# Rescheduling of the activation-side sums, high halves and low halves for the fast products in the merge blocks

A Trainium2 kernel in raw Bass, reviewed for correctness before it was run.

## The reference

~~~python
import jax, jax.numpy as jnp
from jax import lax
import numpy as np
D_MODEL = 2048
BATCH = 1
SEQ = 256
DEPTH = 1
CHUNK = 64
Q_BLOCK = 128
N_MEM = 256
EPS = 1e-6
MLA_HEADS = 16
Q_LORA_RANK = 512
KV_LORA_RANK = 512
QK_NOPE_DIM = 128
QK_ROPE_DIM = 64
V_HEAD_DIM = 128
ROPE_BASE = 10000.0
MLA_WIDTH = MLA_HEADS * V_HEAD_DIM
MLSTM_HEADS = 8
MLSTM_QK_DIM = 128
MLSTM_V_DIM = 256
MLSTM_CONV = 4
MLSTM_QK_WIDTH = MLSTM_HEADS * MLSTM_QK_DIM
MLSTM_V_WIDTH = MLSTM_HEADS * MLSTM_V_DIM
CROSS_HEADS = 4
CROSS_HEAD_DIM = 128
CROSS_WIDTH = CROSS_HEADS * CROSS_HEAD_DIM
D_FF = 5632
FFN_CONV = 3
IN_SPLITS = (Q_LORA_RANK, KV_LORA_RANK, QK_ROPE_DIM,
             MLSTM_QK_WIDTH, MLSTM_QK_WIDTH, MLSTM_V_WIDTH, MLSTM_HEADS, MLSTM_HEADS, MLSTM_V_WIDTH,
             D_MODEL, D_MODEL)
IN_WIDTH = (Q_LORA_RANK + KV_LORA_RANK + QK_ROPE_DIM + 2 * MLSTM_QK_WIDTH + MLSTM_V_WIDTH
            + 2 * MLSTM_HEADS + MLSTM_V_WIDTH + 2 * D_MODEL)
kernel_name = "hybrid_mla_mlstm_gated_streaming_layer"
def rms_norm(x, g):
    xf = x.astype(jnp.float32)
    y = xf * lax.rsqrt(jnp.mean(xf * xf, axis=-1, keepdims=True) + EPS)
    return (y * g.astype(jnp.float32)).astype(x.dtype)
def causal_dwconv(x, w):
    k_width, s = w.shape[0], x.shape[1]
    xp = jnp.pad(x, ((0, 0), (k_width - 1, 0), (0, 0)))
    return sum(xp[:, j:j + s] * w[j] for j in range(k_width))
def rope_tables(positions):
    inv_freq = ROPE_BASE ** (-jnp.arange(0, QK_ROPE_DIM, 2, dtype=jnp.float32) / QK_ROPE_DIM)
    ang = positions.astype(jnp.float32)[..., None] * inv_freq
    return jnp.cos(ang), jnp.sin(ang)
def apply_rope(x, cos, sin):
    half = x.shape[-1] // 2
    x1, x2 = x[..., :half], x[..., half:]
    return jnp.concatenate([x1 * cos - x2 * sin, x2 * cos + x1 * sin], axis=-1).astype(x.dtype)
def mla_attention(z_qa, z_kv, z_kpe, cos, sin, g_qa, w_qb, g_kva, w_kvb,
                  g_qn_nope, g_qn_pe, g_kn_nope, g_kn_pe):
    b, s, _ = z_qa.shape
    q = (rms_norm(z_qa, g_qa) @ w_qb).reshape(b, s, MLA_HEADS, QK_NOPE_DIM + QK_ROPE_DIM)
    kv = (rms_norm(z_kv, g_kva) @ w_kvb).reshape(b, s, MLA_HEADS, QK_NOPE_DIM + V_HEAD_DIM)
    q_nope = rms_norm(q[..., :QK_NOPE_DIM], g_qn_nope)
    q_pe = apply_rope(rms_norm(q[..., QK_NOPE_DIM:], g_qn_pe), cos[:, :, None], sin[:, :, None])
    k_nope = rms_norm(kv[..., :QK_NOPE_DIM], g_kn_nope)
    v = kv[..., QK_NOPE_DIM:]
    k_pe = apply_rope(rms_norm(z_kpe, g_kn_pe), cos, sin)
    scale = (QK_NOPE_DIM + QK_ROPE_DIM) ** -0.5
    outs = []
    for j in range(s // Q_BLOCK):
        q0, q1 = j * Q_BLOCK, (j + 1) * Q_BLOCK
        k_end = q1
        sc = (jnp.einsum('bqhd,bkhd->bhqk', q_nope[:, q0:q1], k_nope[:, :k_end])
              + jnp.einsum('bqhr,bkr->bhqk', q_pe[:, q0:q1], k_pe[:, :k_end])).astype(jnp.float32) * scale
        q_chunk = (q0 + jnp.arange(Q_BLOCK)) // CHUNK
        k_chunk = jnp.arange(k_end) // CHUNK
        sc = jnp.where(k_chunk[None, :] <= q_chunk[:, None], sc, -jnp.inf)
        p = jax.nn.softmax(sc, axis=-1).astype(v.dtype)
        outs.append(jnp.einsum('bhqk,bkhd->bqhd', p, v[:, :k_end]))
    return jnp.concatenate(outs, axis=1).reshape(b, s, MLA_WIDTH)
def mlstm(zq, zk, zv, zi, zf, zo, conv_qk, b_if, g_hnorm):
    b, s, _ = zq.shape
    h_, dk, dv, l_ = MLSTM_HEADS, MLSTM_QK_DIM, MLSTM_V_DIM, CHUNK
    nc = s // l_
    qk = jax.nn.silu(causal_dwconv(jnp.concatenate([zq, zk], axis=-1), conv_qk))
    def to_chunks(t, d):
        return t.astype(jnp.float32).reshape(b, nc, l_, h_, d).transpose(1, 0, 3, 2, 4)
    q = to_chunks(qk[..., :MLSTM_QK_WIDTH], dk) * (dk ** -0.5)
    k = to_chunks(qk[..., MLSTM_QK_WIDTH:], dk)
    v = to_chunks(zv, dv)
    gates = (jnp.concatenate([zi, zf], axis=-1) + b_if).astype(jnp.float32)
    def gate_chunks(t):
        return t.reshape(b, nc, l_, h_).transpose(1, 0, 3, 2)
    log_i = gate_chunks(gates[..., :h_])
    bcum = jnp.cumsum(gate_chunks(jax.nn.log_sigmoid(gates[..., h_:])), axis=-1)
    causal = jnp.tril(jnp.ones((l_, l_), dtype=bool))
    def step(carry, inp):
        c_mat, n_vec, m = carry
        qc, kc, vc, bc, ic = inp
        logw = jnp.where(causal, bc[..., :, None] - bc[..., None, :] + ic[..., None, :], -jnp.inf)
        inter = bc + m[..., None]
        m_t = jnp.maximum(inter, jnp.max(logw, axis=-1))
        w_intra = jnp.exp(logw - m_t[..., None])
        w_inter = jnp.exp(inter - m_t)
        sc = jnp.einsum('bhtd,bhsd->bhts', qc, kc) * w_intra
        num = w_inter[..., None] * jnp.einsum('bhtd,bhde->bhte', qc, c_mat) + jnp.einsum('bhts,bhse->bhte', sc, vc)
        den = w_inter * jnp.einsum('bhtd,bhd->bht', qc, n_vec) + jnp.sum(sc, axis=-1)
        h = num / jnp.maximum(jnp.abs(den), jnp.exp(-m_t))[..., None]
        b_last = bc[..., -1]
        logu = b_last[..., None] - bc + ic
        m_new = jnp.maximum(b_last + m, jnp.max(logu, axis=-1))
        decay = jnp.exp(b_last + m - m_new)
        u = jnp.exp(logu - m_new[..., None])
        c_mat = decay[..., None, None] * c_mat + jnp.einsum('bhs,bhsd,bhse->bhde', u, kc, vc)
        n_vec = decay[..., None] * n_vec + jnp.einsum('bhs,bhsd->bhd', u, kc)
        return (c_mat, n_vec, m_new), h
    init = (jnp.zeros((b, h_, dk, dv), jnp.float32), jnp.zeros((b, h_, dk), jnp.float32),
            jnp.zeros((b, h_), jnp.float32))
    _, h = lax.scan(step, init, (q, k, v, bcum, log_i))
    h = h.transpose(1, 0, 3, 2, 4).reshape(b, s, h_, dv)
    h = rms_norm(h, g_hnorm).reshape(b, s, MLSTM_V_WIDTH).astype(zq.dtype)
    return h * jax.nn.sigmoid(zo)
def cross_attend(u, mm, wq_c, wk_c, wv_c, g_cq, g_ck, wo_c):
    b, s, _ = u.shape
    n_mem = mm.shape[1]
    q = rms_norm((u @ wq_c).reshape(b, s, CROSS_HEADS, CROSS_HEAD_DIM), g_cq)
    k = rms_norm((mm @ wk_c).reshape(b, n_mem, CROSS_HEADS, CROSS_HEAD_DIM), g_ck)
    v = (mm @ wv_c).reshape(b, n_mem, CROSS_HEADS, CROSS_HEAD_DIM)
    sc = jnp.einsum('bqhd,bkhd->bhqk', q, k).astype(jnp.float32) * (CROSS_HEAD_DIM ** -0.5)
    p = jax.nn.softmax(sc, axis=-1).astype(v.dtype)
    o = jnp.einsum('bhqk,bkhd->bqhd', p, v).reshape(b, s, CROSS_WIDTH)
    return o @ wo_c
def conv_glu_ffn(u, w_up, conv_ffn, b_conv_ffn, w_down):
    h = causal_dwconv(u @ w_up, conv_ffn) + b_conv_ffn
    return (jax.nn.silu(h[..., :D_FF]) * h[..., D_FF:]) @ w_down
def hybrid_layer(x, mem, cos, sin, g_mix, w_in, g_qa, w_qb, g_kva, w_kvb, g_qn_nope, g_qn_pe,
                 g_kn_nope, g_kn_pe, conv_qk, b_if, g_hnorm, p_a, p_b, w_out, g_cross, g_mem,
                 wq_c, wk_c, wv_c, g_cq, g_ck, wo_c, g_ffn, w_up, conv_ffn, b_conv_ffn, w_down):
    split_points = [int(p) for p in np.cumsum(IN_SPLITS)[:-1]]
    z = rms_norm(x, g_mix) @ w_in
    z_qa, z_kv, z_kpe, zq, zk, zv, zi, zf, zo, gate_a, gate_b = jnp.split(z, split_points, axis=-1)
    y_a = mla_attention(z_qa, z_kv, z_kpe, cos, sin, g_qa, w_qb, g_kva, w_kvb,
                        g_qn_nope, g_qn_pe, g_kn_nope, g_kn_pe)
    y_b = mlstm(zq, zk, zv, zi, zf, zo, conv_qk, b_if, g_hnorm)
    merged = jax.nn.sigmoid(gate_a) * (y_a @ p_a) + jax.nn.sigmoid(gate_b) * (y_b @ p_b)
    x = x + merged @ w_out
    x = x + cross_attend(rms_norm(x, g_cross), rms_norm(mem, g_mem), wq_c, wk_c, wv_c, g_cq, g_ck, wo_c)
    x = x + conv_glu_ffn(rms_norm(x, g_ffn), w_up, conv_ffn, b_conv_ffn, w_down)
    return x
def setup_inputs(seed: int = 0) -> dict:
    key = jax.random.key(seed)
    ks = iter(jax.random.split(key, 64))
    f32 = jnp.float32
    def w(shape, fan_in):
        return jax.random.normal(next(ks), (DEPTH,) + shape, f32) * (fan_in ** -0.5)
    def gain(shape):
        return 1.0 + 0.05 * jax.random.normal(next(ks), (DEPTH,) + shape, f32)
    x = jax.random.normal(next(ks), (BATCH, SEQ, D_MODEL), f32)
    mem = jax.random.normal(next(ks), (BATCH, N_MEM, D_MODEL), f32)
    offset = jax.random.randint(next(ks), (BATCH, 1), 0, 4096, dtype=jnp.int32)
    positions = (offset + jnp.arange(SEQ, dtype=jnp.int32)[None, :]).astype(jnp.int32)
    b_i = 0.1 * jax.random.normal(next(ks), (DEPTH, MLSTM_HEADS), f32)
    b_f = jnp.linspace(3.0, 6.0, MLSTM_HEADS, dtype=f32)[None, :] + 0.1 * jax.random.normal(next(ks), (DEPTH, MLSTM_HEADS), f32)
    return {
        "x": x,
        "mem": mem,
        "positions": positions,
        "g_mix": gain((D_MODEL,)),
        "w_in": w((D_MODEL, IN_WIDTH), D_MODEL),
        "g_qa": gain((Q_LORA_RANK,)),
        "w_qb": w((Q_LORA_RANK, MLA_HEADS * (QK_NOPE_DIM + QK_ROPE_DIM)), Q_LORA_RANK),
        "g_kva": gain((KV_LORA_RANK,)),
        "w_kvb": w((KV_LORA_RANK, MLA_HEADS * (QK_NOPE_DIM + V_HEAD_DIM)), KV_LORA_RANK),
        "g_qn_nope": gain((QK_NOPE_DIM,)),
        "g_qn_pe": gain((QK_ROPE_DIM,)),
        "g_kn_nope": gain((QK_NOPE_DIM,)),
        "g_kn_pe": gain((QK_ROPE_DIM,)),
        "conv_qk": w((MLSTM_CONV, 2 * MLSTM_QK_WIDTH), MLSTM_CONV),
        "b_if": jnp.concatenate([b_i, b_f], axis=-1),
        "g_hnorm": gain((MLSTM_HEADS, MLSTM_V_DIM)),
        "p_a": w((MLA_WIDTH, D_MODEL), MLA_WIDTH),
        "p_b": w((MLSTM_V_WIDTH, D_MODEL), MLSTM_V_WIDTH),
        "w_out": w((D_MODEL, D_MODEL), D_MODEL),
        "g_cross": gain((D_MODEL,)),
        "g_mem": gain((D_MODEL,)),
        "wq_c": w((D_MODEL, CROSS_WIDTH), D_MODEL),
        "wk_c": w((D_MODEL, CROSS_WIDTH), D_MODEL),
        "wv_c": w((D_MODEL, CROSS_WIDTH), D_MODEL),
        "g_cq": gain((CROSS_HEAD_DIM,)),
        "g_ck": gain((CROSS_HEAD_DIM,)),
        "wo_c": w((CROSS_WIDTH, D_MODEL), CROSS_WIDTH),
        "g_ffn": gain((D_MODEL,)),
        "w_up": w((D_MODEL, 2 * D_FF), D_MODEL),
        "conv_ffn": w((FFN_CONV, 2 * D_FF), FFN_CONV),
        "b_conv_ffn": 0.01 * jax.random.normal(next(ks), (DEPTH, 2 * D_FF), f32),
        "w_down": w((D_FF, D_MODEL), D_FF),
    }
def reference(x, mem, positions, g_mix, w_in, g_qa, w_qb, g_kva, w_kvb, g_qn_nope, g_qn_pe,
              g_kn_nope, g_kn_pe, conv_qk, b_if, g_hnorm, p_a, p_b, w_out, g_cross, g_mem,
              wq_c, wk_c, wv_c, g_cq, g_ck, wo_c, g_ffn, w_up, conv_ffn, b_conv_ffn, w_down):
    cos, sin = rope_tables(positions)
    for l in range(DEPTH):
        x = hybrid_layer(x, mem, cos, sin, g_mix[l], w_in[l], g_qa[l], w_qb[l], g_kva[l], w_kvb[l],
                         g_qn_nope[l], g_qn_pe[l], g_kn_nope[l], g_kn_pe[l], conv_qk[l], b_if[l],
                         g_hnorm[l], p_a[l], p_b[l], w_out[l], g_cross[l], g_mem[l], wq_c[l], wk_c[l],
                         wv_c[l], g_cq[l], g_ck[l], wo_c[l], g_ffn[l], w_up[l], conv_ffn[l],
                         b_conv_ffn[l], w_down[l])
    return x
_drawn_inputs = setup_inputs
def setup_inputs(seed=0):
    import zlib
    import numpy as np
    out = dict(_drawn_inputs(seed))
    spreads = {}
    factors = {'g_qa': 8.0,
     'g_kva': 8.0,
     'g_qn_nope': 8.0,
     'g_qn_pe': 8.0,
     'g_kn_nope': 8.0,
     'g_kn_pe': 8.0,
     'g_hnorm': 3.684,
     'g_cross': 8.0,
     'g_mem': 7.056,
     'g_cq': 8.0,
     'g_ck': 8.0,
     'b_conv_ffn': 54.561,
     'g_ffn': 8.0}
    for name, (base, spread) in spreads.items():
        noise = np.random.default_rng([zlib.crc32(name.encode()), seed]).standard_normal(out[name].shape)
        drawn = base * np.exp(spread * noise) if base else spread * noise
        out[name] = __import__('jax').numpy.asarray(drawn.astype(out[name].dtype))
    for name, factor in factors.items():
        out[name] = (out[name] * factor).astype(out[name].dtype)
    return out
~~~

## The kernel before

This version passed the check below.

Parts that the change does not touch are left out, as marked.

~~~python
import math
import numpy as np
from contextlib import ExitStack
import concourse.bass as bass
from concourse import mybir
F32 = mybir.dt.float32
F32R = mybir.dt.float32r
BF16 = mybir.dt.bfloat16
I32 = mybir.dt.int32
ALU = mybir.AluOpType
ACT = mybir.ActivationFunctionType
AX_X = mybir.AxisListType.X
P = 128
D = 2048
T = 256
TT = T // P
KC = D // P
HALF_ROOT = math.sqrt(0.5)
EPS = 1e-6
LORA = 512
LC = LORA // P
MLA_HEADS = 16
PAIRS = MLA_HEADS // 2
NOPE, ROPE = 128, 64
ROPE_BASE = 10000.0
MLA_SCALE = float(NOPE + ROPE) ** -0.5
ML_HEADS, ML_DK, ML_DV = 8, 128, 256
ML_SCALE = float(ML_DK) ** -0.5
CROSS_HEADS = 4
CROSS_SCALE = 128.0 ** -0.5
D_FF = 5632
FC = D_FF // P
CHUNK = 64
BLK = 512
NBLK = D // BLK
KPB = KC // 2
SLOTS = 4
N_NARROW = 2
G_QA = 0
G_NARROW = G_QA + KPB
G_KV = G_NARROW + N_NARROW
G_QK = G_KV + KPB
G_MLA = G_QK + KPB
MLA_PER = 2 + 2 + KPB
G_ML = G_MLA + PAIRS * MLA_PER
G_MERGE = G_ML + NBLK * KPB
MBLOCKS = 7
MFORM = ({2: 0, 6: 1}, {2: 0, 4: 2, 6: 1}, {2: 3, 6: 4}, {2: 3, 4: 5, 6: 4}) + ({3: 6, 6: 7},) * 3
MFAST = [sorted(forms) for forms in MFORM]
MFIRST = [sum(len(at) for at in MFAST[:b]) for b in range(MBLOCKS + 1)]
MSUMS = MFIRST[MBLOCKS]
MFORMS = 8
G_GB = G_MERGE + MBLOCKS * 2 * KPB
G_WOUT = G_GB + KPB
FORM_AT = {(0, 1): 1, (0, 2): 2, (0, 5): 3, (2, 1): 4, (2, 2): 5, (2, 5): 6, (4, 2): 7}
MG_BANK = (2, 0, 4, 0)
G_WOUTS = [G_WOUT, G_WOUT + KPB]
G_WIDE = G_WOUT + 2 * KPB
WFAST = (4, 6)
WSUMS = MSUMS + len(WFAST)
WFORMS = MFORMS + len(WFAST)
WMAIN, WEXTRA = (2, 3, 6, 7), (0, 1, 4, 5)
X1_BANK = (2, 0, 0, 2)
G_CK = G_WIDE + 2 * KPB
G_CQ = G_CK + KPB
G_CV = G_CQ + KPB
G_WO = G_CV + KPB
G_UP = G_WO + NBLK * 2
UP_ITER = D_FF // BLK
UP_PER = 2 * KPB
G_DOWN = G_UP + UP_ITER * UP_PER
QN = FC // 2
FAST_AT = ((4, 7, 10, 13, 15, 17, 19), (3, 5, 7, 9, 11, 13, 15, 17, 19))
FORMS = max(len(at) for at in FAST_AT)
def _order(at):
    fast = [2 * i for i in range(1, len(at) + 1)]
    plain = [q for q in range(QN) if q not in fast]
    return [fast.pop(0) if p in at else plain.pop(0) for p in range(QN)]
ORDER = [_order(at) for at in FAST_AT]
FAST = [(j, p, ORDER[j][p] // 2 - 1) for j in range(2) for p in FAST_AT[j]]
G_END = G_DOWN + FC * 2
N5, N7, N6, N3 = (slice(i * P, (i + 1) * P) for i in range(4))
COLS = {}
_at = 0
for _name, _n in (("g_mem", KC), ("g_cross", KC), ("g_ffn", KC), ("g_qa", LC), ("g_kva", LC),
                  ("g_hnorm", KC), ("g_qn_nope", 1), ("g_kn_nope", 1), ("g_qn_pe", 1), ("g_kn_pe", 1),
                  ("g_qn_swap", 1), ("g_cq", 1), ("g_ck", 1), ("inv_freq", 1), ("b_i", 1), ("b_f", 1),
                  ("conv_qk", 64), ("conv_ffn", 2 * FC * 4), ("eps", 1)):
    COLS[_name] = _at
    _at += _n
NCOLS = _at
class Pos:
    def __init__(self, base, j=0, per=0):
        self.base, self.j, self.per = base, j, per
    def n(self, c):
        return self.base + c if self.per == 0 else self.per * self.j + (self.base + c)
    def slot(self, c):
        return (self.base + c) % SLOTS
    def landed(self, c):
        uses = (self.base + c) // SLOTS + 1
        pieces = 32 if (self.base + c) % SLOTS == 0 else 16
        return 16 * uses + pieces if self.per == 0 else (16 * self.per // SLOTS) * self.j + (16 * uses + pieces)
def build(nc, x, x_t, mem, mem_by_feature, positions, cols_d, mats_d, stream, out):
    ctx = ExitStack()
    with ctx:
        def sb(name, shape, dt=F32):
            return ctx.enter_context(nc.sbuf_tensor(name, shape, dt))
        made = {}
        def sem(name):
            if name not in made:
                made[name] = ctx.enter_context(nc.semaphore(name))
            return made[name]
        def region(name, nbytes, *plans):
            res = {}
            for plan in plans:
                with ExitStack() as s:
                    for tname, shape, dt in plan:
                        res[tname] = s.enter_context(nc.sbuf_tensor(tname, shape, dt))
            ctx.enter_context(nc.sbuf_tensor(name, [P, nbytes // 4], F32))
            return res
        cols = sb("cols", [P, NCOLS])
        mats = sb("mats", [P, 5 * P])
        ident, rot = mats[:, 0:P], mats[:, P:2 * P]
        mean_nope, mean_pe, tri = mats[:, 2 * P:3 * P], mats[:, 3 * P:4 * P], mats[:, 4 * P:5 * P]
        tiny = sb("tiny", [P, 64])
        a_tok = sb("a_tok", [P, TT, 8])
        e_tok = sb("e_tok", [P, TT, 8])
        nr = region("n_rc", 8192, [("n_hi_c", [P, 2, BLK], F32R), ("n_sum_c", [P, 2, BLK], F32)],
                    [("n_pad_c", [P, 2, BLK], F32), ("n_lo_c", [P, 2, BLK], F32R)],
                    [("wn_hi", [P, 2, BLK], F32R), ("wn_sum", [P, 2, BLK], F32)],
                    [("wn_pad_c", [P, 2, BLK], F32), ("wn_lo", [P, 2, BLK], F32R)])
        n_hi_c, n_sum_c, n_lo_c = nr["n_hi_c"], nr["n_sum_c"], nr["n_lo_c"]
        wn_hi, wn_sum, wn_lo = nr["wn_hi"], nr["wn_sum"], nr["wn_lo"]
        w_raw = sb("w_raw", [P, SLOTS, 1024])
        w_hi = sb("w_hi", [P, SLOTS, 1024], F32R)
        w_lo = sb("w_lo", [P, SLOTS, 1024], F32R)
        ur = region("u_ru", KC * 2 * T * 4, [("u", [P, KC, 2, T], F32R)],
                    [("u_hi", [P, 4, BLK], F32R), ("h_hi_b", [P, 12, 2, T], F32R)],
                    [("wu_pad", [P, 4096], F32), ("wu_sum", [P, 4, BLK], F32), ("wu_hi", [P, 4, BLK], F32R)],
                    [("wu_pad2", [P, 4096], F32), ("wu_lo", [P, 4, BLK], F32R)])
        wu_sum, wu_hi, wu_lo = (ur[n] for n in ("wu_sum", "wu_hi", "wu_lo"))
        u, u_hi, h_hi_b = (ur[n] for n in ("u", "u_hi", "h_hi_b"))
        rb = region("rb_rc", 2 * 32768,
                    [("y_a", [P, KC, 2, T], F32R), ("y_b", [P, KC, 2, T], F32R)],
# ... lines 145 to 215 left out
        ps = ctx.enter_context(nc.psum_tensor("ps", [P, 8, BLK], F32))
        GEMM, ATT = 0, 4
        LAT_T = (GEMM + 2, ATT + 2)
        STORES = [(bank, (bank % 4) // 2, (2 * (bank // 4) + bank % 2) * BLK) for bank in range(4, 8)]
# ... lines 220 to 259 left out
        MEM_AT = {1: {1: 0, 3: 1, 5: 2, 7: 3}, 2: {0: 4, 1: 5, 3: 6, 5: 7}}
# ... lines 261 to 802 left out
        def _(act):
# ... lines 804 to 1032 left out
                if j:
                    act.wait_ge(sem("ml_scored"), j)
                act.activation(k_st[:], qk[:, 2 * j + ML_HEADS:2 * j + ML_HEADS + 2, :], ACT.Copy
                               ).then_inc(sem("kv_staged"), 1)
            def exponentials(j):
                act.wait_ge(sem("ml_arg"), 4 * j + 4)
                for i in range(2):
                    act.activation(w_ml[:, i, :], w_ml[:, i, :], ACT.Exp).then_inc(sem("ml_w"), 1)
            def stage_v(j):
                act.activation(v_st[:], v_aug[:, :, 2 * j:2 * j + 2, :], ACT.Copy).then_inc(sem("kv_staged"), 1)
            def mlstm_pass(pos, j, bank):
                split(pos, 0)
                for i in range(2):
                    act.wait_ge(sem("ml_formed"), 6 * j + (i + 5))
                    act.activation(w_ml_hi[:, i, :], w_ml[:, i, :], ACT.Copy).then_inc(sem("ml_w"), 1)
                split(pos, 1)
                sigmoid_block(bank)
                split(pos, 2)
                split(pos, 3)
                split(pos, 4)
                act.wait_ge(sem("ml_hn"), 4 * j + 4)
                for i in range(2):
                    for t in range(TT):
                        n = 2 * i + t
                        if n:
                            act.wait_ge(sem("ml_ss"), 4 * j + n)
                        act.activation(junk[:], hn[:, i, t, :], ACT.Square, accum_out=tiny[:, 44 + n:45 + n]
                                       ).then_inc(sem("ml_ss"), 1)
                act.wait_ge(sem("ml_mv"), j + 1)
                act.activation(tiny[:, 48:52], tiny[:, 48:52], ACT.Sqrt).then_inc(sem("ml_rt"), 1)
                split(pos, 5)
                if j < NBLK - 1:
                    stage_k(j + 1)
                    stage_v(j + 1)
                split(pos, 6)
                if j < NBLK - 1:
                    exponentials(j + 1)
                split(pos, 7)
                for i in range(2):
                    act.wait_ge(sem("yb_T"), 2 * j + (i + 1))
                    for half in range(2):
                        n = 2 * i + half
                        act.activation(y_b[:, bass.ds(4 * j + n, 1), 0, :],
                                       ps[:, ATT + 2 + i, half * T:(half + 1) * T], ACT.Copy,
                                       scale=dcol("g_hnorm", 4 * j + n)).then_inc(sem("yb_hi"), 1)
            stage_v(0)
            act.wait_ge(sem("attended"), PAIRS)
            act.wait_ge(sem("ya_lo"), PAIRS)
            stage_k(0)
            exponentials(0)
            for j in range(NBLK):
                mlstm_pass(Pos(G_ML + j * KPB), j, GEMM + 2 * (1 - j % 2))
            sigmoid_block(GEMM + 2)
            def fast_high(g, done, total, highs):
                s = g % SLOTS
                act.wait_ge(landed[s], Pos(g).landed(0))
                act.wait_ge(w_used, g - SLOTS + 1)
                act.activation(w_hi[:, s, BLK:2 * BLK], w_raw[:, s, BLK:2 * BLK], ACT.Copy).then_inc(hi_made, 1)
                act.wait_ge(landed[s + 1], Pos(g + 1).landed(0))
                act.wait_ge(w_used, g + 1 - SLOTS + 1)
                act.activation(w_hi[:, s + 1, :], w_raw[:, s + 1, :], ACT.Copy).then_inc(hi_made, 1)
                if done:
                    act.wait_ge(sem("fast_done"), done)
                for m in range(2):
                    act.wait_ge(sem("u_sums"), 3 * done + 1 + 2 * m)
                    act.activation(highs[:, 2 * m:2 * m + 2, :], total[:, 2 * m:2 * m + 2, :], ACT.Copy
                                   ).then_inc(sem("u_high"), 1)
            def merge_form_high(i):
                hi, total, lo = m_form(i)
                act.wait_ge(sem("n_sums"), 5 * i + 5)
                act.activation(hi, total, ACT.Copy).then_inc(sem("n_high"), 1)
            def merged_high(n):
                for b in range(2):
                    act.wait_ge(sem("mg_T"), 2 * n + b + 1)
                    act.activation(mg_t[:, 4 * n + 2 * b:4 * n + 2 * b + 2, 0, :],
                                   ps[:, MG_BANK[n] + b, :].rearrange("p (k t) -> p k t", k=2), ACT.Copy
                                   ).then_inc(sem("mg_hi"), 1)
            for n in range(MBLOCKS * KPB):
                b, p = n // KPB, n % KPB
                if p == MFAST[b][-1]:
                    act.wait_ge(sem("fast_done"), MFIRST[b + 1])
                    act.activation(um_sum[:, 0, :], ps[:, m_bank(b + 1, 0), :], ACT.Copy).then_inc(sem("extras_read"), 1)
                if n == 0:
                    merge_form_high(0)
                if m_fast(n + 2) is not None:
                    fast_high(G_MERGE + 2 * (n + 2), m_fast(n + 2), um_sum, um_hi)
                else:
                    split(Pos(G_MERGE), 2 * n)
                    split(Pos(G_MERGE), 2 * n + 1)
                if (b, p) in FORM_AT:
                    merge_form_high(FORM_AT[b, p])
                if b == MBLOCKS - 1 and p == 0:
                    merged_high(0)
                if p == KPB - 1 and b >= 4:
                    act.wait_ge(sem("mg_parts"), b + 1)
                    for t in range(TT):
                        act.activation(gsum[:, t, :, :], gsum[:, t, :, :], ACT.Sigmoid, scale=r_x0[:, t:t + 1]
                                       ).then_inc(sem("sgb_made"), 1)
            for c in range(KPB):
                split(Pos(G_GB), c)
                if c in (3, 6):
                    merged_high(c // 3)
            act.wait_ge(sem("mg_made"), 3)
            for t in range(TT):
                act.activation(gsum[:, t, 0, :], ps[:, ATT + 2 + t, :], ACT.Sigmoid, scale=r_x0[:, t:t + 1]
                               ).then_inc(sem("sgb_made"), 1)
            for c in range(3):
                split(Pos(G_WOUT), c)
            merged_high(3)
            def wide_form_high(i):
                act.wait_ge(sem("n_sums"), 5 * (MFORMS + i) + 5)
                act.activation(wn_hi[:, i, :], wn_sum[:, i, :], ACT.Copy).then_inc(sem("n_high"), 1)
            for c in range(3, KPB):
                split(Pos(G_WOUT), c)
                if c == 5:
                    wide_form_high(0)
            for c in range(KPB):
                split(Pos(G_WOUTS[1]), c)
                if c in MEM_AT[1]:
                    mem_high(MEM_AT[1][c])
                if c == 0:
                    wide_form_high(1)
                if c == 1:
                    block_squares("x1", 0, 40)
                if c in (2, 6):
                    mem_squares(c // 4)
                if c == 4:
                    block_hi("x1", 0, wout_bank(0), "g_cross")
            for p in range(KPB):
                if p == WFAST[-1]:
                    act.wait_ge(sem("fast_done"), WSUMS)
                    act.activation(wu_sum[:, 0, :], ps[:, WEXTRA[0], :], ACT.Copy).then_inc(sem("extras_read"), 1)
                if p + 2 in WFAST:
                    fast_high(G_WIDE + 2 * (p + 2), MSUMS + WFAST.index(p + 2), wu_sum, wu_hi)
                else:
                    split(Pos(G_WIDE), 2 * p)
                    split(Pos(G_WIDE), 2 * p + 1)
                if p in MEM_AT[2]:
                    mem_high(MEM_AT[2][p])
                if p == 0:
                    block_squares("x1", 1, 40)
                    act.wait_ge(sem("norm_mv"), 2)
                    act.activation(tiny[:, 4:6], tiny[:, 2:4], ACT.Sqrt).then_inc(sem("norm_rt"), 1)
                if p == 1:
                    block_hi("x1", 1, wout_bank(1), "g_cross")
            def tok_squares(pre, bank):
                act.activation(c_sq[:], ps[:, bank:bank + 2, :], ACT.Square).then_inc(sem("c_sqd"), 1)
            def tok_root(pre, rms):
                act.wait_ge(sem("c_mv"), ("ck", "cq").index(pre) + 1)
                act.activation(rms, rms, ACT.Sqrt).then_inc(sem("c_rt"), 1)
            for c in range(KPB):
                split(Pos(G_CK), c)
                if c in (1, 2):
                    block_squares("x1", c + 1, 40)
                if c in (3, 4):
                    block_hi("x1", c - 1, X1_BANK[c - 1], "g_cross")
            tok_squares("ck", ATT)
            for c in range(KPB):
                split(Pos(G_CQ), c)
                if c == 1:
                    tok_root("ck", k_rms)
                if c == 5:
                    for b in range(2):
                        act.wait_ge(sem("c_tok_T"), b + 1)
                        act.activation(ck[:, 2 * b:2 * b + 2, :], ps[:, ATT + b, :].rearrange("p (h t) -> p h t", h=2),
                                       ACT.Copy, scale=g_ckq).then_inc(sem("ck_ready"), 1)
            tok_squares("cq", ATT + 2)
            for c in range(KPB - 1):
                if c != 4:
                    split(Pos(G_CV), c)
                if c == 0:
                    tok_root("cq", q_rms)
                if c == 2:
                    act.preload_act_table_set("natural_log_exp_and_others")
                    act.wait_ge(sem("c_tok_T"), 3)
                    act.activation(cq[:, 0:2, :], ps[:, ATT + 2, :].rearrange("p (h t) -> p h t", h=2), ACT.Copy
                                   ).then_inc(sem("cq_ready0"), 1)
                if c == 3:
                    for h in range(CROSS_HEADS):
                        if h == 2:
# ... lines 1213 to 1282 left out
            def forms_high(i):
                act.wait_ge(sem("n_sums"), 4 * i + (5 * WFORMS + 4))
                high, total, low = n_homes(i, i_home)
                act.activation(high, total, ACT.Copy).then_inc(sem("n_high"), 1)
# ... lines 1287 to 1328 left out
        def _(dve):
# ... lines 1330 to 1381 left out
            TWO_PI = 2 * np.pi
# ... lines 1383 to 1385 left out
            BIG = 1.5 * 2.0 ** 23
            PI_IN = 3.1415925
# ... lines 1388 to 1645 left out
                split(pos, 3)
                dve.wait_ge(sem("ml_num"), j + 1)
                step(dve.tensor_copy(tiny[:, 40:44].unsqueeze(2), ps[:, ATT:ATT + 4, ML_DV:ML_DV + 1]))
                step(STT(tiny[:, 56:60], tiny[:, 40:44], -1.0, tiny[:, 40:44], ALU.mult, ALU.max))
                step(TTo(tiny[:, 40:44].rearrange("p (i t) -> p i t", t=TT),
                         tiny[:, 56:60].rearrange("p (i t) -> p i t", t=TT),
                         e_tok[:, :, bass.ds(2 * j, 2)].rearrange("p t i -> p i t"), ALU.max))
                step(dve.reciprocal(tiny[:, 40:44], tiny[:, 40:44]))
                for i in range(2):
                    for t in range(TT):
                        k = 2 * i + t
                        TS(hn[:, i, t, :], ps[:, ATT + k, 0:ML_DV], tiny[:, 40 + k:41 + k], None, ALU.mult
                           ).then_inc(sem("ml_hn"), 1)
                split(pos, 4)
                dve.wait_ge(sem("ml_ss"), 4 * j + 4)
                TS(tiny[:, 48:52], tiny[:, 44:48], 1.0 / ML_DV, EPS, ALU.mult, ALU.add).then_inc(sem("ml_mv"), 1)
                dve.wait_ge(sem("ml_rt"), j + 1)
                step(dve.reciprocal(tiny[:, 52:56], tiny[:, 48:52]))
                dve.wait_ge(sem("sig_made"), TT * j + TT)
                for i in range(2):
                    for t in range(TT):
                        k = 2 * i + t
                        STT(hn[:, i, t, :], hn[:, i, t, :], tiny[:, 52 + k:53 + k],
                            sig[:, t, i * ML_DV:(i + 1) * ML_DV], ALU.mult, ALU.mult).then_inc(sem("yb_tok"), 1)
                split(pos, 5)
                if j < NBLK - 1:
                    exponents(j + 1)
                split(pos, 6)
                if j < NBLK - 1:
                    values_low(j + 1)
                split(pos, 7)
                if j < NBLK - 1:
                    triangles(j + 1)
                else:
                    head_lows(j)
            exponents(0)
            dve.wait_ge(sem("attended"), PAIRS)
            triangles(0)
            values_low(0)
            for j in range(NBLK):
                mlstm_pass(Pos(G_ML + j * KPB), j)
            def fast_sums(g, done, total):
                s = g % SLOTS
                raw = pair_slots(w_raw, s)
                b12, b21, b22 = raw[:, 0:BLK], raw[:, 2 * BLK:3 * BLK], raw[:, 3 * BLK:4 * BLK]
                both = w_raw[:, s:s + 2, BLK:2 * BLK]
                for k in range(2):
                    dve.wait_ge(landed[s + k], Pos(g + k).landed(0))
                if done:
                    dve.wait_ge(sem("fast_done"), done)
                TTo(total[:, 0:2, :], both, b12.unsqueeze(1).broadcast_to([P, 2, BLK]), ALU.add
                    ).then_inc(sem("u_sums"), 1)
                dve.wait_ge(sem("u_sums"), 3 * done + 1)
                TTo(total[:, 2, :], total[:, 0, :], b22, ALU.add).then_inc(sem("u_sums"), 1)
                dve.wait_ge(sem("u_sums"), 3 * done + 2)
                TTo(total[:, 3, :], total[:, 2, :], b21, ALU.add).then_inc(sem("u_sums"), 1)
                dve.wait_ge(sem("u_sums"), 3 * done + 3)
            def fast_lows(g, done, total, highs, lows):
                s = g % SLOTS
                raw, high, low = (pair_slots(w, s) for w in (w_raw, w_hi, w_lo))
                dve.wait_ge(hi_made, g + 1)
                TTo(low[:, BLK:2 * BLK], raw[:, BLK:2 * BLK], high[:, BLK:2 * BLK].bitcast(F32), ALU.subtract
                    ).then_inc(lo_made, 1)
                dve.wait_ge(hi_made, g + 2)
                TTo(low[:, 2 * BLK:4 * BLK], raw[:, 2 * BLK:4 * BLK], high[:, 2 * BLK:4 * BLK].bitcast(F32), ALU.subtract
                    ).then_inc(lo_made, 1)
                for m in range(2):
                    dve.wait_ge(sem("u_high"), 2 * done + m + 1)
                    TTo(lows[:, 2 * m:2 * m + 2, :], total[:, 2 * m:2 * m + 2, :],
                        highs[:, 2 * m:2 * m + 2, :].bitcast(F32), ALU.subtract).then_inc(sem("u_low"), 1)
            def extra_sums(block, extra, total):
                e1, e5, e6, e7 = (ps[:, extra(b), :] for b in range(4))
                c11, c12, c21, c22 = (total[:, b, :] for b in range(4))
                read = sem("extras_read")
                dve.wait_ge(read, 5 * block + 1)
                TTo(c21, e6, c11, ALU.add).then_inc(read, 1)
                dve.wait_ge(read, 5 * block + 2)
                STT(c12, e5, -1.0, c21, ALU.mult, ALU.subtract).then_inc(read, 1)
                dve.wait_ge(read, 5 * block + 3)
                TTo(c21, e7, c21, ALU.add).then_inc(read, 1)
                dve.wait_ge(read, 5 * block + 4)
                STT(c22, e5, -1.0, c21, ALU.mult, ALU.subtract).then_inc(read, 1)
                dve.wait_ge(read, 5 * block + 5)
            def merge_form_sums(i):
                b = (0, 0, 1, 2, 2, 3, 4, 4)[i]
                act_t, q = m_acts[b], [p for p in MFAST[b] if MFORM[b][p] == i][0]
                hi, dst, lo = m_form(i)
                h1, h2 = n_raw[:, 0, :], n_raw[:, 1, :]
                early, late = slice(0, P), slice(P, T)
                if i in (4, 5):
                    dve.wait_ge(sem("fast_done"), MFIRST[2])
                if i == 6:
                    dve.wait_ge(w_used, G_MERGE + 4 * KPB)
                TTo(n_raw[:], act_t[:, 2 * q:2 * q + 2, 0, :].bitcast(F32), act_t[:, 2 * q:2 * q + 2, 1, :].bitcast(F32),
                    ALU.add).then_inc(sem("n_sums"), 1)
                dve.wait_ge(sem("n_sums"), 5 * i + 1)
                TTo(dst[:, N5], h2[:, late], h1[:, late], ALU.subtract).then_inc(sem("n_sums"), 1)
                TTo(dst[:, N7], h1[:, early], h1[:, late], ALU.subtract).then_inc(sem("n_sums"), 1)
                dve.wait_ge(sem("n_sums"), 5 * i + 3)
                STT(dst[:, N6], dst[:, N5], -1.0, h1[:, early], ALU.mult, ALU.subtract).then_inc(sem("n_sums"), 1)
                dve.wait_ge(sem("n_sums"), 5 * i + 4)
                TTo(dst[:, N3], dst[:, N6], h2[:, early], ALU.add).then_inc(sem("n_sums"), 1)
            def merge_form_low(i):
                hi, total, lo = m_form(i)
                dve.wait_ge(sem("n_high"), i + 1)
                TTo(lo, total, hi.bitcast(F32), ALU.subtract).then_inc(sem("n_low"), 1)
            def part(tensor, n):
                return tensor[:, n // 2, :, n % 2, :]
            def merge_main(b):
                dst = (pa[:, 0], pa[:, 1], pb[:, 0], pb[:, 1], gsum[:], gsum[:], gsum[:])[b]
                dve.wait_ge(w_used, G_MERGE + 2 * KPB * (b + 1))
                for t in range(TT):
                    main = ps[:, m_bank(b, 2 * t):m_bank(b, 2 * t) + 2, :]
                    done = TTo(dst[:, t], main, um_sum[:, 2 * t:2 * t + 2, :], ALU.add)
                done.then_inc(sem("mg_parts"), 1)
            def gate_a(n):
                dve.wait_ge(sem("sgb_made"), TT * n)
                step(TTo(part(pa, n), part(pa, n), gsum[:, :, 1, :], ALU.mult))
            def gate_b(n):
                dve.wait_ge(sem("sgb_made"), TT * (n + 1))
                step(TTo(part(pb, n), part(pb, n), gsum[:, :, 0, :], ALU.mult))
                TTo(part(pb, n), part(pb, n), part(pa, n), ALU.add).then_inc(sem("mg_made"), 1)
            def merged_low(n):
                for b in range(2):
                    dve.wait_ge(sem("mg_hi"), 2 * n + b + 1)
                    TTo(mg_t[:, 4 * n + 2 * b:4 * n + 2 * b + 2, 1, :],
                        ps[:, MG_BANK[n] + b, :].rearrange("p (k t) -> p k t", k=2),
                        mg_t[:, 4 * n + 2 * b:4 * n + 2 * b + 2, 0, :].bitcast(F32), ALU.subtract
                        ).then_inc(sem("mg_lo"), 1)
            merge_form_sums(0)
            merge_form_low(0)
            for n in range(MBLOCKS * KPB):
                b, p = n // KPB, n % KPB
                if p == MFAST[b][-1]:
                    extra_sums(b, lambda c: m_bank(b + 1, c), um_sum)
                if p == KPB - 1:
                    merge_main(b)
                done = m_fast(n + 2)
                if done is not None:
                    g = G_MERGE + 2 * (n + 2)
                    if p + 2 == MFAST[b][0] and b:
                        dve.wait_ge(sem("mg_parts"), b)
                    fast_sums(g, done, um_sum)
                    fast_lows(g, done, um_sum, um_hi, um_lo)
                else:
                    split(Pos(G_MERGE), 2 * n)
                    split(Pos(G_MERGE), 2 * n + 1)
                if (b, p - 1) in FORM_AT:
                    merge_form_low(FORM_AT[b, p - 1])
                if (b, p) in FORM_AT:
                    merge_form_sums(FORM_AT[b, p])
                if (b, p) == (1, 5):
                    dve.wait_ge(sem("sig_made"), TT * (NBLK + 1))
                    dve.wait_ge(sem("mg_parts"), 1)
                    step(TTo(part(pa, 0), part(pa, 0), sig[:], ALU.mult))
                if b in (5, 6) and p == 3:
                    gate_a(b - 4)
                if b in (5, 6) and p == 5:
                    gate_b(b - 5)
                if b == MBLOCKS - 1 and p == 0:
                    merged_low(0)
            for c in range(KPB):
                split(Pos(G_GB), c)
                if c == 0:
                    gate_a(3)
                    gate_b(2)
                if c in (3, 6):
                    merged_low(c // 3)
            gate_b(3)
            for c in range(3):
                split(Pos(G_WOUT), c)
            merged_low(3)
            def x1_add(n):
                dve.wait_ge(w_used, G_WOUTS[n] + KPB)
                for t in range(TT):
                    if n == 0:
                        dve.wait_ge(sem(f"x_again{t}"), 16)
                    xs = x_tok[:, t, n * BLK:(n + 1) * BLK]
                    TTo(xs, ps[:, wout_bank(n) + t, :], xs, ALU.add).then_inc(sem("x1_made"), 1)
            def wide_form_sums(i):
                f, q, dst = MFORMS + i, WFAST[i], wn_sum[:, i, :]
                h1, h2 = wn_raw[:, 0, :], wn_raw[:, 1, :]
                early, late = slice(0, P), slice(P, T)
                TTo(wn_raw[:], mg_t[:, 2 * q:2 * q + 2, 0, :].bitcast(F32), mg_t[:, 2 * q:2 * q + 2, 1, :].bitcast(F32),
                    ALU.add).then_inc(sem("n_sums"), 1)
                dve.wait_ge(sem("n_sums"), 5 * f + 1)
                TTo(dst[:, N5], h2[:, late], h1[:, late], ALU.subtract).then_inc(sem("n_sums"), 1)
                TTo(dst[:, N7], h1[:, early], h1[:, late], ALU.subtract).then_inc(sem("n_sums"), 1)
                dve.wait_ge(sem("n_sums"), 5 * f + 3)
                STT(dst[:, N6], dst[:, N5], -1.0, h1[:, early], ALU.mult, ALU.subtract).then_inc(sem("n_sums"), 1)
                dve.wait_ge(sem("n_sums"), 5 * f + 4)
                TTo(dst[:, N3], dst[:, N6], h2[:, early], ALU.add).then_inc(sem("n_sums"), 1)
            def wide_form_low(i):
                dve.wait_ge(sem("n_high"), MFORMS + i + 1)
                TTo(wn_lo[:, i, :], wn_sum[:, i, :], wn_hi[:, i, :].bitcast(F32), ALU.subtract
                    ).then_inc(sem("n_low"), 1)
            for c in range(3, KPB):
                split(Pos(G_WOUT), c)
                if c == 5:
                    wide_form_sums(0)
                if c == 7:
                    wide_form_low(0)
            TTo(g_ckq, col("g_cq"), col("g_ck"), ALU.mult)
            x1_add(0)
            for c in range(KPB):
                split(Pos(G_WOUTS[1]), c)
                if c == 0:
                    wide_form_sums(1)
                if c in MEM_AT[1]:
                    mem_low(MEM_AT[1][c])
                if c == 2:
                    wide_form_low(1)
                if c == 4:
                    block_lo("x1", 0, wout_bank(0), "g_cross")
                if c == 7:
                    dve.wait_ge(sem("norm_ss"), TT + TT)
                    TS(tiny[:, 2:4], tiny[:, 0:2], 1.0 / D, EPS, ALU.mult, ALU.add).then_inc(sem("norm_mv"), 1)
            x1_add(1)
            for p in range(KPB):
                if p == WFAST[-1]:
                    extra_sums(MBLOCKS, lambda c: WEXTRA[c], wu_sum)
                if p == 2:
                    block_lo("x1", 1, wout_bank(1), "g_cross")
                if p + 2 in WFAST:
                    g, done = G_WIDE + 2 * (p + 2), MSUMS + WFAST.index(p + 2)
                    fast_sums(g, done, wu_sum)
                    fast_lows(g, done, wu_sum, wu_hi, wu_lo)
                else:
                    split(Pos(G_WIDE), 2 * p)
                    split(Pos(G_WIDE), 2 * p + 1)
                if p in MEM_AT[2]:
                    mem_low(MEM_AT[2][p])
                if p == 1:
                    dve.wait_ge(sem("norm_rt"), 2)
                    dve.reciprocal(r_mem, tiny[:, 4:6]).then_inc(sem("norm_r"), 1)
                    step(TS(eps_mem, tiny[:, 2:4], EPS, None, ALU.mult))
            late = x_tok[:, :, 2 * BLK:4 * BLK]
            TTo(late, late, wu_sum[:].rearrange("p (t n) c -> p t (n c)", t=TT), ALU.add).then_inc(sem("wide_sums"), 1)
            dve.wait_ge(w_used, G_CK)
            dve.wait_ge(sem("wide_sums"), 1)
# ... lines 1886 to 2016 left out
            def form_sums(i):
# ... lines 2018 to 2020 left out
                early, late = slice(0, P), slice(P, T)
                TTo(dst[:, N5], h2[:, late], h1[:, late], ALU.subtract).then_inc(sem("n_sums"), 1)
                TTo(dst[:, N7], h1[:, early], h1[:, late], ALU.subtract).then_inc(sem("n_sums"), 1)
                dve.wait_ge(sem("n_sums"), 4 * i + (5 * WFORMS + 2))
                STT(dst[:, N6], dst[:, N5], -1.0, h1[:, early], ALU.mult, ALU.subtract).then_inc(sem("n_sums"), 1)
                dve.wait_ge(sem("n_sums"), 4 * i + (5 * WFORMS + 3))
                TTo(dst[:, N3], dst[:, N6], h2[:, early], ALU.add).then_inc(sem("n_sums"), 1)
            def forms_low(i):
                dve.wait_ge(sem("n_high"), i + (WFORMS + 1))
# ... lines 2030 to 2097 left out
def lay_out(i):
# ... lines 2099 to 2180 left out
    for name in ("g_qn_pe", "g_kn_pe"):
        put(name, np.tile(np.asarray(i[name])[0], 2))
    pe_gain = np.asarray(i["g_qn_pe"])[0]
    put("g_qn_swap", np.tile(np.concatenate([pe_gain[ROPE // 2:], pe_gain[:ROPE // 2]]), 2))
    inv = f(ROPE_BASE) ** (-np.arange(0, ROPE, 2, dtype=f) / f(ROPE))
    put("inv_freq", np.tile(inv.astype(f), 4))
# ... lines 2187 to 2209 left out
def kernel(**inputs):
# ... lines 2211 to 2214 left out
    for name, a in lay_out(inputs).items():
        a = np.ascontiguousarray(a)
        arrays[f"in_{name}"] = a
        args.append(nc.dram_tensor(f"in_{name}", a.shape, mybir.dt.from_np(a.dtype), kind="ExternalInput").ap())
    out = nc.dram_tensor("out", (T, D), F32, kind="ExternalOutput").ap()
# ... lines 2220 to 2223 left out
~~~

## The change

The merge phase builds eight activation forms, each a DVE sum chain, an ACT rounding to a high half and a DVE subtraction for the low half. One table, `FORM_AT`, used to fix all three stages, so ACT asked for a form's high half in the same step in which DVE was still summing it. The change gives each stage its own table and moves forms 3 and 6 forward. Their sums now follow forms 2 and 5 directly, with high and low halves one and two steps later. A wait on `n_sums` protects the shared scratch `n_raw` where two sum chains run back to back.

~~~diff
--- before.py
+++ after.py
@@ -51,9 +51,11 @@
 MSUMS = MFIRST[MBLOCKS]
 MFORMS = 8
 G_GB = G_MERGE + MBLOCKS * 2 * KPB
 G_WOUT = G_GB + KPB
-FORM_AT = {(0, 1): 1, (0, 2): 2, (0, 5): 3, (2, 1): 4, (2, 2): 5, (2, 5): 6, (4, 2): 7}
+FORM_SUMS = {(0, 1): (1,), (0, 2): (2, 3), (2, 1): (4,), (2, 2): (5, 6), (4, 2): (7,)}
+FORM_HIGH = {(0, 1): 1, (0, 2): 2, (0, 3): 3, (2, 1): 4, (2, 2): 5, (2, 3): 6, (4, 2): 7}
+FORM_LOW = {(0, 2): 1, (0, 3): 2, (0, 4): 3, (2, 2): 4, (2, 3): 5, (2, 4): 6, (4, 3): 7}
 MG_BANK = (2, 0, 4, 0)
 G_WOUTS = [G_WOUT, G_WOUT + KPB]
 G_WIDE = G_WOUT + 2 * KPB
 WFAST = (4, 6)
@@ -1118,10 +1120,10 @@
                     fast_high(G_MERGE + 2 * (n + 2), m_fast(n + 2), um_sum, um_hi)
                 else:
                     split(Pos(G_MERGE), 2 * n)
                     split(Pos(G_MERGE), 2 * n + 1)
-                if (b, p) in FORM_AT:
-                    merge_form_high(FORM_AT[b, p])
+                if (b, p) in FORM_HIGH:
+                    merge_form_high(FORM_HIGH[b, p])
                 if b == MBLOCKS - 1 and p == 0:
                     merged_high(0)
                 if p == KPB - 1 and b >= 4:
                     act.wait_ge(sem("mg_parts"), b + 1)
@@ -1731,8 +1733,10 @@
                 act_t, q = m_acts[b], [p for p in MFAST[b] if MFORM[b][p] == i][0]
                 hi, dst, lo = m_form(i)
                 h1, h2 = n_raw[:, 0, :], n_raw[:, 1, :]
                 early, late = slice(0, P), slice(P, T)
+                if i in (3, 6):
+                    dve.wait_ge(sem("n_sums"), 5 * i)
                 if i in (4, 5):
                     dve.wait_ge(sem("fast_done"), MFIRST[2])
                 if i == 6:
                     dve.wait_ge(w_used, G_MERGE + 4 * KPB)
@@ -1789,12 +1793,12 @@
                     fast_lows(g, done, um_sum, um_hi, um_lo)
                 else:
                     split(Pos(G_MERGE), 2 * n)
                     split(Pos(G_MERGE), 2 * n + 1)
-                if (b, p - 1) in FORM_AT:
-                    merge_form_low(FORM_AT[b, p - 1])
-                if (b, p) in FORM_AT:
-                    merge_form_sums(FORM_AT[b, p])
+                if (b, p) in FORM_LOW:
+                    merge_form_low(FORM_LOW[b, p])
+                for i in FORM_SUMS.get((b, p), ()):
+                    merge_form_sums(i)
                 if (b, p) == (1, 5):
                     dve.wait_ge(sem("sig_made"), TT * (NBLK + 1))
                     dve.wait_ge(sem("mg_parts"), 1)
                     step(TTo(part(pa, 0), part(pa, 0), sig[:], ALU.mult))
~~~

## The check

The check is the build for the chip, then a run in the instruction-level simulator with its race detector on. The run must end, and the outputs must be finite and agree with the reference within bounds. The ways it can end:

A. it passes
B. a data race: two accesses to the same memory (SBUF, PSUM or DRAM) that nothing orders, a PSUM bank conflict among them
C. a semaphore race: a wait that different increments can meet, or an increment or clear that is not ordered with a wait and can change what the wait sees
D. deadlock or hang: instructions wait on each other for ever, whether the build finds the cycle, the simulator stops, or the run times out
E. NaN or inf turns up in an output or on the way
F. wrong values: finite, but they differ from the reference by more than the check allows
G. a read of memory that was never written or still holds another tile's data, or an access out of bounds
H. the build refuses the kernel: no space, an operand or instruction that the hardware rules do not allow, or a check of the builder such as low-precision accumulation
I. the chip stops the program with an error

## The review, before the run

**Scratch `n_raw`.** Every form writes it with the first `TTo(n_raw[:], ...)` and reads it until the last `TTo(dst[:, N3], dst[:, N6], h2[:, early], ...)`. DVE order alone does not close this write-after-read, so a completed semaphore is needed.
- 0→1, 1→2, 3→4, 4→5 and 6→7: `merge_form_low(i)` lies between. It waits `n_high >= i+1`, which ACT raises only after `n_sums >= 5*i+5`. At (0,2) and (2,2) the `FORM_LOW` test stands before the `FORM_SUMS` loop, so this still holds.
- 2→3 and 5→6 lost that barrier. The new `dve.wait_ge(sem("n_sums"), 5 * i)` gives 15 and 30, exactly the totals after forms 0..2 and 0..5. Closed.

**Counts.** Each form adds five to `n_sums`, and the sums still run in order 0..7. Form 3 moves it from 15 to 20, with inner waits 16, 18 and 19. Form 6 moves it from 30 to 35, with inner waits 31, 33 and 34. ACT waits 15, 20, 30 and 35 for highs 2, 3, 5 and 6. Highs and lows each run once per form and in order, so `n_high` and `n_low` still end at 8. Wide form 0 still starts from 40. Only DVE raises `n_sums` and only ACT raises `n_high`, so no wait can be met by another producer's increment.

**Deadlock.**
- At n=2 DVE takes low 1 (high 1 came at ACT n=1), then sums 2 and 3. ACT does high 2 at n=2 and high 3 at n=3. DVE takes low 2 at n=3.
- At n=4 DVE first does the fast pair for p=6, waiting `fast_done >= 1`, then low 3. The PE needs only form 0 for that, and high 3 precedes ACT's n=4.
- In block 2, sums 5 and 6 sit at n=18. `fast_done >= 5` means that block 1's fast pairs are done, and `w_used >= G_MERGE+32` that block 1 is finished. Splits run about four groups ahead, and that work needs only forms 0..3. High 6 comes at n=19 and low 6 at n=20. There is no cycle.

**Sources.** Form 3 reads `y_b` chunks 4 and 5, produced by mLSTM pass 1. Their ACT and DVE writes precede many completed waits. Form 6 reads chunks 6 and 7 of the block-4 operand, which appears to be the long-standing input.

**Homes.** This is the least trusted place, because `m_form` is not shown.
- Form 3 carried no release wait at (0,5), so its home is not one that forms 0..2 still need in block 1. By (0,2) DVE has waited on `hi_made` values that ACT raised after `w_used` passed into the merge. mLSTM reads by PE and ACT are therefore ordered before it.
- Form 6 keeps its explicit `w_used` release, which does not depend on the step at which it is called.
- The new overlap is that total 2 is live while total 3 is written, and likewise 5 and 6. One shared `total` scratch would break this. The visible layouts (`n_sum_c`/`n_lo_c`, `wn_sum`/`wn_lo`, `wu_sum`/`wu_lo`) overlay each low half on its own sum, so a sum belongs to its form's home. Low halves must survive until the PE uses them, so those homes are distinct.

**Consumers.** Form 3 is first used at (2,2) and form 6 at (4,3). Both are now ready earlier. Forms 4 and 5 keep their `fast_done` wait, and form 7 is unchanged.

**Other.** No shape, dtype, bank or arithmetic changes. No PSUM access moves. A leftover use of `FORM_AT` in the hidden lines would stop the build, but the PE side can choose its form from `MFORM`. The Trainium skill's VectorE page warns of stale data when an operation reads what the one just before it wrote, with no semaphore between them; the added wait orders a write after a read.

Chances: A 87%, B 6%, C 1%, D 2%, E 0.5%, F 2%, G 0.5%, H 1%, I 0%.

Forecast: A.

## The result

The version passed the check. It also gave the right result on a Trainium2 chip.

## An earlier try

An earlier version of this change failed with a data race:

~~~text
RaceCondition: Single-core race (core 0)
WRITE(n_raw) without proper synchronization with prior op READ(n_raw) which is DVE instruction #721, but this WRITE is only synchronized with DVE instructions through #720.
Prior Instruction I-10924 : DVE TensorTensor wait:S[n_sums]>=14 out=[dt.float32@nm_sum_set+1408:[[2048, 128], [1, 128]]] in=[dt.float32@nm_sum_set+1280:[[2048, 128], [1, 128]], dt.float32@n_raw_set+256:[[512, 128], [1, 128]]] op=AluOpType.add  update:S[n_sums]++1
Current Instruction I-10925 : DVE TensorTensor out=[dt.float32@n_raw_set:[[512, 128], [1, 512]]] in=[dt.float32@y_b_set+2048:[[8192, 128], [512, 2], [1, 256]], dt.float32@y_b_set+2304:[[8192, 128], [512, 2], [1, 256]]] op=AluOpType.add  update:S[n_sums]++1
~~~

From that version to this one:

~~~diff
--- before.py
+++ after.py
@@ -1728,18 +1728,20 @@
                 dve.wait_ge(read, 5 * block + 4)
                 STT(c22, e5, -1.0, c21, ALU.mult, ALU.subtract).then_inc(read, 1)
                 dve.wait_ge(read, 5 * block + 5)
             def merge_form_sums(i):
                 b = (0, 0, 1, 2, 2, 3, 4, 4)[i]
                 act_t, q = m_acts[b], [p for p in MFAST[b] if MFORM[b][p] == i][0]
                 hi, dst, lo = m_form(i)
                 h1, h2 = n_raw[:, 0, :], n_raw[:, 1, :]
                 early, late = slice(0, P), slice(P, T)
+                if i in (3, 6):
+                    dve.wait_ge(sem("n_sums"), 5 * i)
                 if i in (4, 5):
                     dve.wait_ge(sem("fast_done"), MFIRST[2])
                 if i == 6:
                     dve.wait_ge(w_used, G_MERGE + 4 * KPB)
                 TTo(n_raw[:], act_t[:, 2 * q:2 * q + 2, 0, :].bitcast(F32), act_t[:, 2 * q:2 * q + 2, 1, :].bitcast(F32),
                     ALU.add).then_inc(sem("n_sums"), 1)
                 dve.wait_ge(sem("n_sums"), 5 * i + 1)
                 TTo(dst[:, N5], h2[:, late], h1[:, late], ALU.subtract).then_inc(sem("n_sums"), 1)
                 TTo(dst[:, N7], h1[:, early], h1[:, late], ALU.subtract).then_inc(sem("n_sums"), 1)
~~~

## Which parts matter

Each of these was run through the same check:

- the change without its part at lines 1735 to 1735 (from `if i in (4, 5):`) of the kernel before: failed with a data race ("RaceCondition: Single-core race (core 0) / WRITE(n_raw) without proper synchronization with prior op READ(n_raw) which is DVE instruction #721, but this WRITE is only synchronized with DVE instructions through #720. / Prior Instruction I-10924 : DVE TensorTensor wait:S[n_sums]>=14 out=[dt.float32@nm_sum_set+1408:[[2048, 128], [1, 128]]] in=[dt.float32@nm_sum_set+1280:[[2048, 128], [1, 128]], dt.float32@n_raw_set+256:[[512, 128], [1, 128]]] op=AluOpType.add  update:S[n_sums]++1")

## Why

**The scratch `n_raw` between forms 2 and 3 decides this case.** All eight sum chains share `n_raw`. Each chain writes it with `TTo(n_raw[:], ...)` and reads it last in `TTo(dst[:, N3], dst[:, N6], h2[:, early], ALU.add)`.

In the kernel before, `FORM_AT` put form 2 at (0,2) and form 3 at (0,5), so `merge_form_low(2)` ran between them at (0,3). Its wait, `dve.wait_ge(sem("n_high"), i + 1)`, needs an ACT increment that comes only after `act.wait_ge(sem("n_sums"), 5 * i + 5)`. It therefore ordered form 2's last read before form 3's write. The new entry `(0, 2): (2, 3)` calls the two chains with nothing between them, and that order is gone.

The added line `if i in (3, 6): dve.wait_ge(sem("n_sums"), 5 * i)` restores it. For form 3 the value is 15: forms 0, 1 and 2 raise five each.

**The earlier try and the run without the part show that the line is needed.** Both failed with the same report, as far as the second is printed.
- The prior instruction waits `S[n_sums]>=14`, which is 5·2+4, so it is form 2's last add. It reads `n_raw_set+256`, the early half of `h2`.
- The current instruction writes all of `n_raw` from `y_b_set+2048`. A `y_b` chunk is 512 elements, so this is chunks 4 and 5, the operands of form 3.
- "only synchronized with DVE instructions through #720" shows that the order of the DVE queue does not satisfy the check. The wait for 14 covers everything up to form 2's last add but not that add itself.

So 15 is exact. A wait for 14 would leave the last read uncovered. A wait for 16 could never be met, because the sixteenth increment comes from the write behind the wait on the same engine. Neither value was run.

**Forms 5 and 6.** `(2, 2): (5, 6)` makes the same pattern, and the wait is 30. The wait `w_used >= G_MERGE + 4 * KPB` is `G_MERGE + 32`, the end of block 1. Form 5 is first used in block 3, so that wait says nothing of form 5's sums. By this reading the `n_sums` wait is needed here too, but the left-out run removed both cases and reported only the first. Dropping 6 alone was not run.

**Other neighbours.** For every other pair, `merge_form_low` of the earlier form still stands between the chains. At (0,2) and (2,2) the `FORM_LOW` test comes before the `FORM_SUMS` loop.

**Counts and progress.** The chains still run in order 0 to 7 with five increments each, so ACT's waits keep their values. In code order:
- DVE sums form 3 at n=2, ACT takes its high half at n=3, and DVE waits for that at n=4.
- For form 6 the steps are n=18, 19 and 20.

No stage waits for a later stage of its own form. The run ended.

**Homes.** Two sums are now live at once. The report places form 2's N3 at `nm_sum_set+1408`, which is 1024+384: the third 512-wide slot in a row of 2048. That fits a slot of its own for each of forms 0 to 3; four slots cannot hold eight forms apart, so later forms must reuse slots or lie elsewhere. Form 3's own destination does not appear in the report, and `m_form` is not printed. The pass is the evidence that no two live forms collide.

The evidence does not settle whether the new schedule is faster.

## On a chip

This version also gave the right result on a Trainium2 chip. Nothing shown tells whether the chip would go wrong without the wait: the Trainium skill's VectorE page measures stale data for a read after a write on one engine, whereas the report here is a write after a read.

## The review in hindsight

The forecast was right. The deciding step was to ask, for each neighbouring pair of forms, what completed wait lay between the last read of `n_raw` and the next write. The review wrote that "DVE order alone does not close this write-after-read" and that pairs 2→3 and 5→6 "lost that barrier". It then checked 15 and 30 against the totals. The earlier try failed at exactly the 2→3 place.

The review put its least trust in the hidden `m_form` and inferred separate homes from the visible regions. The offset of form 2 in the later report agrees with that inference. No step in the review is contradicted by the runs.

## What to carry to other kernels

When a rescheduling puts two uses of one scratch buffer next to each other, find the wait that used to lie between them, even if it was there for another purpose. Under this race detector, program order on one engine did not order a write after an earlier read. The replacing wait must cover the completion of the last reader itself, as the wait on its own increment does here: a wait carried by that reader covers only what came before it.
